# Rescheduling the deferred block products, Strassen-style combines and scratch stores in the FFN loop

A Trainium2 kernel in Tile, reviewed for correctness before it was run.

## The reference

~~~python
import math
import jax, jax.numpy as jnp
from jax import lax
import numpy as np
D_MODEL = 1024
BATCH = 1
SEQ = 256
DEPTH = 2
DEC_BATCH = 1
DEC_SEQ = 512
PAST_LEN = 128
M_HEADS = 4
M_QK_DIM = 256
M_V_DIM = 256
M_CHUNK = 128
M_IN = 2 * M_HEADS * M_QK_DIM + 2 * M_HEADS * M_V_DIM + 4 * M_HEADS
A_HEADS = 16
A_KV_HEADS = 4
A_GROUP = A_HEADS // A_KV_HEADS
A_HEAD_DIM = 64
WINDOW = 128
A_BLOCK = 128
A_SPAN = A_BLOCK + 2 * WINDOW
A_IN = A_HEADS * A_HEAD_DIM + 2 * A_KV_HEADS * A_HEAD_DIM
NUM_BUCKETS = 32
MAX_DISTANCE = 128
D_FF = 2816
CONV_WIDTH = 3
EPS = 1e-6
N_MIXERS = 2
N_MLSTM_LAYERS = (DEPTH + 1) // 2
N_ATTN_LAYERS = DEPTH // 2
kernel_name = 'hybrid_mlstm_swa_convffn_encoder'
def rmsnorm(x, g):
    xf = x.astype(jnp.float32)
    y = xf * lax.rsqrt(jnp.mean(xf * xf, axis=-1, keepdims=True) + EPS)
    return (y * g.astype(jnp.float32)).astype(x.dtype)
def mlstm_scan(q, k, v, ig, lf):
    B, H, S, DK = q.shape
    DV = v.shape[-1]
    nc = S // M_CHUNK
    chunk = lambda t: jnp.moveaxis(t.reshape(B, H, nc, M_CHUNK, *t.shape[3:]), 2, 0)
    xs = (chunk(q), chunk(k), chunk(v), chunk(ig), chunk(lf))
    tril = jnp.tril(jnp.ones((M_CHUNK, M_CHUNK), dtype=bool))
    def step(carry, inp):
        C, n, m = carry
        qc, kc, vc, igc, lfc = inp
        b = jnp.cumsum(lfc, axis=-1)
        log_d = b[..., :, None] - b[..., None, :] + igc[..., None, :]
        log_d = jnp.where(tril, log_d, -jnp.inf)
        m_inter = b + m[..., None]
        m_t = jnp.maximum(jnp.max(log_d, axis=-1), m_inter)
        s = jnp.einsum('bhtd,bhsd->bhts', qc, kc) * jnp.exp(log_d - m_t[..., None])
        w_inter = jnp.exp(m_inter - m_t)[..., None]
        num = jnp.einsum('bhts,bhse->bhte', s, vc) + w_inter * jnp.einsum('bhtd,bhde->bhte', qc, C)
        den = jnp.sum(s, axis=-1, keepdims=True) + w_inter * jnp.einsum('bhtd,bhd->bht', qc, n)[..., None]
        h = num / jnp.maximum(jnp.abs(den), jnp.exp(-m_t)[..., None])
        b_last = b[..., -1]
        log_w = b_last[..., None] - b + igc
        m_new = jnp.maximum(b_last + m, jnp.max(log_w, axis=-1))
        decay = jnp.exp(b_last + m - m_new)
        w = jnp.exp(log_w - m_new[..., None])
        C_new = decay[..., None, None] * C + jnp.einsum('bhs,bhsd,bhse->bhde', w, kc, vc)
        n_new = decay[..., None] * n + jnp.einsum('bhs,bhsd->bhd', w, kc)
        return (C_new, n_new, m_new), h
    init = (jnp.zeros((B, H, DK, DV), jnp.float32), jnp.zeros((B, H, DK), jnp.float32),
            jnp.zeros((B, H), jnp.float32))
    _, hs = lax.scan(step, init, xs)
    return jnp.moveaxis(hs, 0, 2).reshape(B, H, S, DV)
def mlstm_mixer(h, w_in, b_gate, head_g, w_out):
    B, S, _ = h.shape
    qk = M_HEADS * M_QK_DIM
    vw = M_HEADS * M_V_DIM
    proj = h @ w_in
    q = proj[..., :qk]
    k = proj[..., qk:2 * qk]
    v = proj[..., 2 * qk:2 * qk + vw]
    o = proj[..., 2 * qk + vw:2 * qk + 2 * vw]
    gates = (proj[..., 2 * qk + 2 * vw:] + b_gate).astype(jnp.float32).reshape(B, S, 2, 2, M_HEADS)
    gates = jnp.transpose(gates, (2, 3, 0, 4, 1))
    heads = lambda t, d: jnp.transpose(t.reshape(B, S, M_HEADS, d), (0, 2, 1, 3)).astype(jnp.float32)
    qh = heads(q, M_QK_DIM) * (M_QK_DIM ** -0.5)
    kh = heads(k, M_QK_DIM)
    vh = heads(v, M_V_DIM)
    h_fwd = mlstm_scan(qh, kh, vh, gates[0, 0], jax.nn.log_sigmoid(gates[0, 1]))
    rev = lambda t: jnp.flip(t, axis=2)
    h_bwd = rev(mlstm_scan(rev(qh), rev(kh), rev(vh), rev(gates[1, 0]),
                           rev(jax.nn.log_sigmoid(gates[1, 1]))))
    hs = h_fwd + h_bwd
    hs = hs * lax.rsqrt(jnp.mean(hs * hs, axis=-1, keepdims=True) + EPS) * head_g.astype(jnp.float32)[None, :, None, :]
    hs = jnp.transpose(hs, (0, 2, 1, 3)).reshape(B, S, vw).astype(h.dtype)
    return (hs * jax.nn.sigmoid(o)) @ w_out
def t5_bucket(rel):
    nb = NUM_BUCKETS // 2
    max_exact = nb // 2
    ret = jnp.where(rel > 0, nb, 0)
    n = jnp.abs(rel)
    nf = jnp.maximum(n, 1).astype(jnp.float32)
    large = max_exact + (jnp.log(nf / max_exact) / math.log(MAX_DISTANCE / max_exact)
                         * (nb - max_exact)).astype(jnp.int32)
    large = jnp.minimum(large, nb - 1)
    return ret + jnp.where(n < max_exact, n, large)
def swa_mixer(h, w_in, sink, rel_bias, w_out):
    B, S, _ = h.shape
    qw = A_HEADS * A_HEAD_DIM
    kw = A_KV_HEADS * A_HEAD_DIM
    proj = h @ w_in
    q = proj[..., :qw].reshape(B, S, A_KV_HEADS, A_GROUP, A_HEAD_DIM)
    k = proj[..., qw:qw + kw].reshape(B, S, A_KV_HEADS, A_HEAD_DIM)
    v = proj[..., qw + kw:].reshape(B, S, A_KV_HEADS, A_HEAD_DIM)
    k_pad = jnp.pad(k, ((0, 0), (WINDOW, WINDOW), (0, 0), (0, 0)))
    v_pad = jnp.pad(v, ((0, 0), (WINDOW, WINDOW), (0, 0), (0, 0)))
    a_idx = jnp.arange(A_BLOCK)[:, None]
    c_idx = jnp.arange(A_SPAN)[None, :]
    rel = c_idx - WINDOW - a_idx
    band = jnp.abs(rel) <= WINDOW
    bias = jnp.transpose(rel_bias.astype(jnp.float32)[t5_bucket(rel)], (2, 0, 1))
    bias = bias.reshape(A_KV_HEADS, A_GROUP, A_BLOCK, A_SPAN)
    sink_l = sink.astype(jnp.float32).reshape(1, A_KV_HEADS, A_GROUP, 1, 1)
    scale = A_HEAD_DIM ** -0.5
    def block(i):
        qb = lax.dynamic_slice_in_dim(q, i * A_BLOCK, A_BLOCK, axis=1)
        kb = lax.dynamic_slice_in_dim(k_pad, i * A_BLOCK, A_SPAN, axis=1)
        vb = lax.dynamic_slice_in_dim(v_pad, i * A_BLOCK, A_SPAN, axis=1)
        s = jnp.einsum('bqkgd,bckd->bkgqc', qb, kb).astype(jnp.float32) * scale + bias
        key_pos = i * A_BLOCK - WINDOW + jnp.arange(A_SPAN)
        valid = band & ((key_pos >= 0) & (key_pos < S))[None, :]
        s = jnp.where(valid, s, -jnp.inf)
        m = jnp.maximum(jnp.max(s, axis=-1, keepdims=True), sink_l)
        p = jnp.exp(s - m)
        denom = jnp.sum(p, axis=-1, keepdims=True) + jnp.exp(sink_l - m)
        ob = jnp.einsum('bkgqc,bckd->bqkgd', p / denom, vb.astype(jnp.float32))
        return ob.astype(h.dtype)
    outs = lax.map(block, jnp.arange(S // A_BLOCK))
    outs = jnp.moveaxis(outs, 0, 1).reshape(B, S, qw)
    return outs @ w_out
def conv_ffn(h, w_up, conv_w, conv_b, w_down):
    u = h @ w_up
    u = lax.conv_general_dilated(u, conv_w[:, None, :], window_strides=(1,),
                                 padding=((CONV_WIDTH // 2, CONV_WIDTH // 2),),
                                 dimension_numbers=('NWC', 'WIO', 'NWC'),
                                 feature_group_count=2 * D_FF) + conv_b
    g = u[..., :D_FF]
    val = u[..., D_FF:]
    return (jax.nn.silu(g) * val) @ w_down
def trunk(x, c, adaln_w, adaln_b, norm_g, mlstm_w_in, mlstm_b_gate, mlstm_head_g, mlstm_w_out,
          attn_w_in, attn_sink, attn_w_out, rel_bias, ffn_w_up, ffn_conv_w, ffn_conv_b, ffn_w_down,
          final_g):
    for l in range(DEPTH):
        mod = jax.nn.silu(c) @ adaln_w[l] + adaln_b[l]
        sh1, sc1, g1, sh2, sc2, g2 = [t[:, None, :] for t in jnp.split(mod, 6, axis=-1)]
        h = rmsnorm(x, norm_g[l, 0]) * (1 + sc1) + sh1
        if l % N_MIXERS == 0:
            j = l // N_MIXERS
            y = mlstm_mixer(h, mlstm_w_in[j], mlstm_b_gate[j], mlstm_head_g[j], mlstm_w_out[j])
        else:
            j = l // N_MIXERS
            y = swa_mixer(h, attn_w_in[j], attn_sink[j], rel_bias, attn_w_out[j])
        x = x + g1 * y
        h = rmsnorm(x, norm_g[l, 1]) * (1 + sc2) + sh2
        x = x + g2 * conv_ffn(h, ffn_w_up[l], ffn_conv_w[l], ffn_conv_b[l], ffn_w_down[l])
    return rmsnorm(x, final_g)
def setup_inputs(seed: int = 0) -> dict:
    key = jax.random.key(seed)
    ks = jax.random.split(key, 24)
    nrm = lambda k, shape, s: jax.random.normal(k, shape, jnp.float32) * s
    d = D_MODEL
    ig_bias = nrm(ks[6], (N_MLSTM_LAYERS, 2, 1, M_HEADS), 0.1)
    f_bias = 3.0 + 3.0 * jax.random.uniform(ks[7], (N_MLSTM_LAYERS, 2, 1, M_HEADS), jnp.float32)
    b_gate = jnp.concatenate([ig_bias, f_bias], axis=2).reshape(N_MLSTM_LAYERS, 4 * M_HEADS)
    return {
        'x_prompt': nrm(ks[0], (BATCH, SEQ, d), 1.0),
        'x_sample': nrm(ks[1], (DEC_BATCH, DEC_SEQ, d), 1.0),
        'c_prompt': nrm(ks[2], (BATCH, d), 1.0),
        'c_sample': nrm(ks[3], (DEC_BATCH, d), 1.0),
        'adaln_w': nrm(ks[4], (DEPTH, d, 6 * d), 0.5 * d ** -0.5),
        'adaln_b': nrm(ks[5], (DEPTH, 6 * d), 0.02),
        'norm_g': 1.0 + nrm(ks[8], (DEPTH, 2, d), 0.05),
        'mlstm_w_in': nrm(ks[9], (N_MLSTM_LAYERS, d, M_IN), d ** -0.5),
        'mlstm_b_gate': b_gate,
        'mlstm_head_g': 1.0 + nrm(ks[10], (N_MLSTM_LAYERS, M_HEADS, M_V_DIM), 0.05),
        'mlstm_w_out': nrm(ks[11], (N_MLSTM_LAYERS, M_HEADS * M_V_DIM, d), (M_HEADS * M_V_DIM) ** -0.5),
        'attn_w_in': nrm(ks[12], (N_ATTN_LAYERS, d, A_IN), d ** -0.5),
        'attn_sink': nrm(ks[13], (N_ATTN_LAYERS, A_HEADS), 0.5),
        'attn_w_out': nrm(ks[14], (N_ATTN_LAYERS, A_HEADS * A_HEAD_DIM, d), (A_HEADS * A_HEAD_DIM) ** -0.5),
        'rel_bias': nrm(ks[15], (NUM_BUCKETS, A_HEADS), 0.5),
        'ffn_w_up': nrm(ks[16], (DEPTH, d, 2 * D_FF), d ** -0.5),
        'ffn_conv_w': nrm(ks[17], (DEPTH, CONV_WIDTH, 2 * D_FF), CONV_WIDTH ** -0.5),
        'ffn_conv_b': nrm(ks[18], (DEPTH, 2 * D_FF), 0.02),
        'ffn_w_down': nrm(ks[19], (DEPTH, D_FF, d), D_FF ** -0.5),
        'final_g': 1.0 + nrm(ks[20], (d,), 0.05),
    }
def reference(x_prompt, x_sample, c_prompt, c_sample, adaln_w, adaln_b, norm_g, mlstm_w_in,
              mlstm_b_gate, mlstm_head_g, mlstm_w_out, attn_w_in, attn_sink, attn_w_out, rel_bias,
              ffn_w_up, ffn_conv_w, ffn_conv_b, ffn_w_down, final_g):
    y_prompt = trunk(x_prompt, c_prompt, adaln_w, adaln_b, norm_g, mlstm_w_in, mlstm_b_gate,
                     mlstm_head_g, mlstm_w_out, attn_w_in, attn_sink, attn_w_out, rel_bias,
                     ffn_w_up, ffn_conv_w, ffn_conv_b, ffn_w_down, final_g)
    y_sample = trunk(x_sample, c_sample, adaln_w, adaln_b, norm_g, mlstm_w_in, mlstm_b_gate,
                     mlstm_head_g, mlstm_w_out, attn_w_in, attn_sink, attn_w_out, rel_bias,
                     ffn_w_up, ffn_conv_w, ffn_conv_b, ffn_w_down, final_g)
    return (y_prompt, y_sample)
_drawn_inputs = setup_inputs
def setup_inputs(seed=0):
    import zlib
    import numpy as np
    out = dict(_drawn_inputs(seed))
    spreads = {}
    factors = {'mlstm_head_g': 6.641, 'attn_sink': 40.988, 'rel_bias': 2.807, 'ffn_conv_b': 7.192}
    for name, (base, spread) in spreads.items():
        noise = np.random.default_rng([zlib.crc32(name.encode()), seed]).standard_normal(out[name].shape)
        drawn = base * np.exp(spread * noise) if base else spread * noise
        out[name] = __import__('jax').numpy.asarray(drawn.astype(out[name].dtype))
    for name, factor in factors.items():
        out[name] = (out[name] * factor).astype(out[name].dtype)
    return out
~~~

## The kernel before

This version passed the check below.

Parts that the change does not touch are left out, as marked.

~~~python
from contextlib import ExitStack, contextmanager, nullcontext
from itertools import chain
import numpy as np
import concourse.bacc as bacc
import concourse.bass as bass
import concourse.tile as tile
from concourse import mybir
from concourse.bass_utils import run_bass_kernel_spmd
F32 = mybir.dt.float32
R = mybir.dt.float32r
AF = mybir.ActivationFunctionType
ALU = mybir.AluOpType
P = 128
D = 1024
KC = D // P
T = 768
SEQS = ((256, 768), (0, 256))
SAMPLE, PROMPT = (256, 768, 0), (0, 256, 1)
RANGES = ((256, 512, 0), (512, 768, 0), PROMPT)
H = T // 2
HALVES = ((0, H, None), (H, T, None))
GAP = 4
TG = T + GAP
DEPTH = 2
FF = 2816
FC = FF // P
NPART = FC // 2
SOLO = 2
NBLK = 8
EPS = 1e-6
LAG = 3
GROUP = 3
AHEAD = 6
HELD = float("inf")
BIG = 1.0e30
WINDOW = 128
NG = 0
AB = NG + 32
CW = AB + 96
CB = CW + 264
HG = CB + 88
FG = HG + 8
SK = FG + 8
BG = SK + 16
CT = BG + 2
NCST = CT + 16
ID = 0
MF = ID + P
MB = MF + P
OH = MB + P
NKC = OH + 512
U_MIN = 0
U_MOUT = 16
U_AIN = 20
U_AOUT = 26
U_FFN = 30
N_UNITS = U_FFN + DEPTH * NPART * 3
PAIRED = (0, 4, 1, 5, 2, 6, 3, 7)
def col(t):
    return t + (GAP if t >= 256 else 0)
def pieces(c0, c1):
    return [(max(c0, s0), min(c1, s1), q) for q, (s0, s1) in enumerate(SEQS) if max(c0, s0) < min(c1, s1)]
class Norm:
# ... lines 64 to 74 left out
    def square(self, c):
# ... lines 76 to 79 left out
        if 2 <= len(self.sums) and self.count < KC - self.on_pe:
            acc = self.sums[0]
            self.adds.tensor_tensor(acc, acc, self.sums.pop(), ALU.add)
        self.count += 1
    count = 0
# ... lines 85 to 96 left out
    def stages(self):
# ... lines 98 to 101 left out
        if pm is not None:
            self.begin(KC)
        else:
            pm = net.pa()
            for b in range(nb):
                for i, sq in enumerate(self.sums):
                    net.mm(pm[:, 2 * b : 2 * b + 2], sq[:, b * P : (b + 1) * P], net.inv, i == 0, i == len(self.sums) - 1)
        r = net.nt.tile([P, nb], F32, tag="nr", name=net.nm("nr"), bufs=3)
        mean = pm[:, : 2 * nb].rearrange("p (b s) -> p b s", s=2)[:, :, 0]
        if self.last:
            nc.scalar.activation(r, mean, AF.Copy, bias=EPS)
        else:
            nc.vector.tensor_scalar(r, mean, EPS, None, ALU.add)
        nc.gpsimd.tensor_tensor(r, r, net.mhalf[:, :nb], ALU.pow)
# ... lines 116 to 125 left out
class Net:
    def __init__(self, tc, ctx, io):
        self.tc, self.nc, self.io = tc, tc.nc, io
        pool = lambda n, **k: ctx.enter_context(tc.tile_pool(name=n, bufs=1, **k))
# ... lines 130 to 134 left out
        self.psp = pool("psum", space=bass.MemoryType.PSUM)
        self.dp = pool("scratch", space=bass.MemoryType.DRAM)
        self.turn = 0
        self.n = 0
# ... lines 139 to 173 left out
    def banks(self, fixed):
        with self.tc.tile_pool(name="ps", bufs=1, space=bass.MemoryType.PSUM, reuse_waits="tile") as self.pb:
            self.bank = [self.pb.tile([P, 512], F32, name=self.nm("ps")) for _ in range(4)] if fixed else None
            yield
    def ps(self):
        if self.bank is None:
            return self.pb.tile([P, 512], F32, tag="ps", name=self.nm("ps"), bufs=4)
        self.turn += 1
        return self.bank[self.turn % 4]
    def pa(self):
        return self.psp.tile([P, 512], F32, tag="pa", name=self.nm("pa"), bufs=4)
    def slab(self, shape, dt=F32):
        return self.big.tile(shape, dt, tag="slab", name=self.nm("slab"), bufs=6)
    def tmp(self, shape, dt=F32):
        return self.nt.tile(shape, dt, tag="nt", name=self.nm("nt"), bufs=8)
    def cst(self, col, n=1):
        return self.cstt[:, col : col + n]
    def mm(self, out, lhsT, rhs, start, stop):
        self.nc.tensor.matmul(out, lhsT, rhs, start=start, stop=stop)
    def fp_copy_split(self, hi, lo, src, scale=None):
        nc = self.nc
        if scale is None:
            nc.scalar.copy(hi, src)
            return nc.vector.tensor_tensor(lo, src, hi.bitcast(F32), ALU.subtract)
        else:
            nc.scalar.activation(hi, src, AF.Copy, scale=scale)
            return nc.vector.scalar_tensor_tensor(lo, src, scale, hi.bitcast(F32), ALU.mult, ALU.subtract)
    def raw(self, src):
        t = self.stg.tile([P, 1024], F32, tag="raw", name=self.nm("raw"), bufs=5)
        self.nc.sync.dma_start(t, src)
        return t
    def load(self, u, h):
        return self.raw(self.io["w"][u, :, h * 1024 : (h + 1) * 1024])
    def split(self, src):
        hi = self.stg.tile([P, 1024], R, tag="whi", name=self.nm("whi"), bufs=3)
        lo = self.stg.tile([P, 1024], R, tag="wlo", name=self.nm("wlo"), bufs=3)
        self.fp_copy_split(hi, lo, src)
        return hi, lo
    def halves(self, u):
        for h in range(2):
            yield h, self.early.pop((u, h), None) or self.split(self.load(u, h))
    def ahead(self, u, h):
        self.early[u, h] = self.split(self.load(u, h))
    def step(self, gen, n=1):
        for _ in range(n):
            next(gen, None)
    def gemmT(self, w, q):
        for o in self.gemmT_steps(w, q):
            pass
        self.tick((5.2, 2.6)[q])
        return o
    def gemmT_steps(self, w, q, bank=None):
        s0, s1 = SEQS[q]
        wh, wl = (t.rearrange("p (k m) -> p k m", k=KC) for t in w)
        o = (bank or self.ps())[:, : s1 - s0]
        for k in range(KC):
            ah, al = self.hh[:, k, s0:s1], self.hl[:, k, s0:s1]
# ... lines 231 to 234 left out
    def window(self, items):
        bank = {}
        for rng in RANGES:
            self.ready(rng)
            c0, c1, q = rng
            s0, s1 = SEQS[q]
            for i, (w, consume) in enumerate(items):
                if (i, q) not in bank:
                    bank[i, q] = self.pa() if q else self.ps()
                wh, wl = (t.rearrange("p (k m) -> p k m", k=KC) for t in w)
                o = bank[i, q][:, c0 - s0 : c1 - s0]
                for k in range(KC):
                    ah, al = self.hh[:, k, c0:c1], self.hl[:, k, c0:c1]
# ... lines 248 to 251 left out
                if c1 == s1:
                    consume(q, bank[i, q][:, : s1 - s0])
    def gemmN(self, u, evac):
        ws = []
# ... lines 256 to 267 left out
    def setup(self):
        nc, io, cp = self.nc, self.io, self.cp
        self.cstt = cp.tile([P, NCST], F32, name="cstt")
        nc.sync.dma_start(self.cstt, io["cst"])
        self.kct = cp.tile([P, 3 * P], F32, name="kct")
        nc.sync.dma_start(self.kct[:, :P], io["kc"][:, :P])
        self.ident = self.kct[:, ID : ID + P]
        self.ones = cp.tile([P, P], F32, name="ones")
        nc.vector.memset(self.ones, 1.0)
        self.inv = cp.tile([P, 2], F32, name="inv")
        nc.vector.memset(self.inv, 1.0 / D)
        self.mhalf = cp.tile([P, 8], F32, name="mhalf")
        nc.vector.memset(self.mhalf, -0.5)
        self.silc = cp.tile([P, KC, 32], F32, name="silc")
# ... lines 282 to 285 left out
        self.mod = [cp.tile([P, 48, 2], F32, name=f"mod{l}") for l in range(DEPTH)]
        self.gain = [[cp.tile([P, KC, 2], F32, name=f"gain{l}{i}") for i in range(2)] for l in range(DEPTH)]
        self.zh = self.hp.tile([P, 4, 4, H], R, name="zh")
        self.zl = self.hp.tile([P, 4, 4, H], R, name="zl")
        flat = lambda z: z.rearrange("p a b c -> p (a b c)").rearrange("p (k t) -> p k t", k=KC)
        self.hh, self.hl = flat(self.zh), flat(self.zl)
    def load_x(self, src, ranges=RANGES, xt=None):
        xt = xt or [self.slab([P, 4, T]) for _ in range(2)]
        for c0, c1, _ in ranges:
            for i in range(2):
                self.nc.sync.dma_start(xt[i][:, :, c0:c1], src[:, 4 * i : 4 * i + 4, c0:c1])
        return xt
    def save_x(self, xt, dst, rng):
        c0, c1, _ = rng
        for i in range(2):
            self.nc.sync.dma_start(dst[:, 4 * i : 4 * i + 4, c0:c1], xt[i][:, :, c0:c1])
    def adaln(self, l, th):
        nc = self.nc
        hold = None
        def fetch(i):
# ... lines 306 to 312 left out
            if z == 0:
                hold = self.slab([P, 3, 1024])
            nc.sync.dma_start(hold[:, z], src)
            return hold[:, z]
        ps = self.ps()
# ... lines 318 to 327 left out
        sb = self.stg.tile([P, 2, 256], F32, tag="raw", name=self.nm("sb"), bufs=5)
# ... lines 329 to 352 left out
    def adaln_g(self, l, grp):
# ... lines 354 to 360 left out
        for k in range(0, KC, 2):
            with self.tc.manual_schedule(engines={mybir.EngineType.PE}):
                for z in (1, 0):
                    for g in range(4):
# ... lines 365 to 372 left out
        sb = self.stg.tile([P, 2, P], F32, tag="raw", name=self.nm("sb"), bufs=5)
# ... lines 374 to 391 left out
    def adaln_v(self, l, pool):
# ... lines 393 to 400 left out
        for grp, k in rows:
            if k == 0:
                acc = pool.tile([P, 2, 1024], F32, tag="ada", name=self.nm("ada"), bufs=1)
# ... lines 404 to 421 left out
            sb = self.stg.tile([P, 2, 256], F32, tag="raw", name=self.nm("sb"), bufs=5)
# ... lines 423 to 481 left out
    def resid(self, xt, o, l, gc, c, rng):
        c0, c1, q = rng
        x = xt[c // 4][:, c % 4, c0:c1]
        self.nc.vector.scalar_tensor_tensor(x, o, self.mod[l][:, gc + c, q : q + 1], x, ALU.mult, ALU.add)
    def out_proj(self, u0, act, xt, l, apply):
        def tiles():
            kept = []
# ... lines 489 to 526 left out
    def mlstm(self, pool, gw, xt):
        nc, io = self.nc, self.io
        T6 = T // P
        G = 36
        A = self.slab([P, 4, T])
        B = self.slab([P, 4, T])
# ... lines 533 to 569 left out
        md = self.dp.tile([G, T], F32, name="mrows")
        nc.sync.dma_start(md, M)
        aT = pool.tile([P, T6, G], F32, name="aT")
        eT = pool.tile([P, T6, G], F32, name="eT")
# ... lines 574 to 579 left out
        for h in range(4):
# ... lines 581 to 622 left out
            for q, (s0, s1) in enumerate(SEQS):
                n = (s1 - s0) // P
                for j in range(n):
                    kj = s0 // P + j
                    ks = slice(kj * P, (kj + 1) * P)
                    S = self.pa()[:, : s1 - s0]
# ... lines 629 to 634 left out
                    E = pool.tile([P, 640], F32, tag="E", name=self.nm("E"), bufs=2)
# ... lines 636 to 646 left out
                    if q == 0:
                        t = [pool.tile([P, 640], R, tag="PT", name=self.nm("PT"), bufs=8) for _ in range(2)]
# ... lines 649 to 665 left out
            ss = pool.tile([P, T6], F32, tag="ss", name=self.nm("ss"), bufs=2)
            for q, (s0, s1) in enumerate(SEQS):
# ... lines 668 to 670 left out
                for i in range(n):
                    ti = s0 // P + i
                    hs = pool.tile([P, 256], F32, tag="hs", name=self.nm("hs"), bufs=4)
                    hq.append(hs)
                    dn = pool.tile([P, 2], F32, tag="dn", name=self.nm("dn"), bufs=4)
# ... lines 676 to 693 left out
                    sq = pool.tile([P, 256], F32, tag="sq", name=self.nm("sq"), bufs=1)
# ... lines 695 to 712 left out
        for u in range(4):
            for c, w in self.halves(U_MIN + 12 + u):
                ch = 2 * u + c
                for q, (s0, s1) in enumerate(SEQS):
                    o = self.gemmT(w, q)
                    self.step(self.fill)
                    sg = pool.tile([P, s1 - s0], F32, tag="E", name=self.nm("sg"), bufs=2)
# ... lines 720 to 723 left out
    def swa(self, pool):
        nc, io = self.nc, self.io
        self.turn = 3
        oh = pool.tile([33, 512], F32, tag="t", name="oh", bufs=4)
        nc.sync.dma_start(oh, io["kc"][0:33, OH : OH + 512])
        rb = pool.tile([33, 16], F32, name="rb")
# ... lines 730 to 764 left out
        bs = pool.tile([16, 512], F32, tag="t", name="bs", bufs=4)
        nc.scalar.activation(bs, pb, AF.Copy, scale=-1.0)
        nsk = pool.tile([P, 16], F32, name="nsk")
        nc.vector.tensor_scalar(nsk, self.cst(SK, 16), -1.0, None, ALU.mult)
        bd = self.dp.tile([16, 512], F32, name="brow")
        nc.sync.dma_start(bd, bs)
        v = pool.tile([P, T // P, 256], F32, name="vn")
# ... lines 772 to 813 left out
        def scores(b):
            j, kv = b.j, b.j // 2
            if j not in bias:
                bias[j] = []
                for e in range(2):
                    bt = pool.tile([P, 384], F32, tag="bt", name=self.nm("bt"), bufs=3)
# ... lines 820 to 827 left out
            K = b.K
            b.t = t = pool.tile([P, 2, 386], F32, tag="t", name=self.nm("t"), bufs=4)
            nc.scalar.copy(t[:, :, K : K + 1], nsk[:, 2 * j : 2 * j + 2].unsqueeze(2))
            st = pool.tile([P, 6], F32, tag="st", name=self.nm("st"), bufs=6)
            low, sm, rd = (st[:, 2 * z : 2 * z + 2] for z in range(3))
            for e in range(2):
                S = self.pa()[:, :K]
# ... lines 835 to 849 left out
        def flip(b):
            b.pt = pool.tile([P, 2, 384], F32, tag="pt", name=self.nm("pt"), bufs=5)
# ... lines 852 to 882 left out
        done = 0
        with self.tc.manual_schedule(engines={mybir.EngineType.PE}):
            for x in range(nb + LAG + 1):
                while done < min(113, AHEAD + (x + 1) * (113 - AHEAD) // 40) + max(0, 14 * (x - 40) // 10):
# ... lines 887 to 897 left out
    def quarter(self, i):
# ... lines 899 to 901 left out
        if i < 6:
            return [[y(z)[:, 4 * i - 8 + k] for k in range(4)] for z in (self.zh, self.zl)]
        return self.b22
    def combined(self, l, i, pool):
        nc = self.nc
        one = lambda dt: pool.tile([P, H], dt, tag="bq", name=self.nm("bq"), bufs=8)
# ... lines 908 to 920 left out
        def apply(x, pr, rng):
# ... lines 922 to 927 left out
            (_, _, q), = pieces(*rng[:2])
            held = self.slab([P, KC, H])
            stt = nc.vector.scalar_tensor_tensor
            sh = lambda c: self.mod[l][:, 24 * i + c, q : q + 1]
            dsh = pool.tile([P, 4], F32, name="dsh")
            nc.vector.tensor_tensor(
                dsh, self.mod[l][:, 24 * i + 4 : 24 * i + 8, q], self.mod[l][:, 24 * i : 24 * i + 4, q], ALU.subtract
            )
            def scale(c):
                stt(held[:, c], x(c), self.gain[l][i][:, c, q : q + 1], pr, ALU.mult, ALU.mult)
            late = []
            def put_late(j, k, src):
# ... lines 940 to 943 left out
            def flush():
                while late:
                    nc.vector.tensor_tensor(*late.pop(), ALU.subtract)
            for k in range(4):
                scale(k)
                stt(full[k], held[:, k], sh(k), full[k], ALU.add, ALU.subtract)
                put_late(self.T1, k, full[k])
                yield HELD
# ... lines 952 to 956 left out
            for k in range(4):
                stt(full[k], held[:, 4 + k], sh(4 + k), full[k], ALU.add, ALU.subtract)
                put_late(self.T2, k, full[k])
                yield HELD
            for k in range(4):
                nc.vector.tensor_tensor(full[4 + k], full[4 + k], full[k], ALU.subtract)
                put_late(self.T4, k, full[4 + k])
                yield HELD
            self.b22 = [[one(R) for _ in range(4)] for _ in range(2)]
            for k in range(4):
                hi, lo = self.b22[0][k], self.b22[1][k]
                nc.scalar.activation(hi, held[:, 4 + k], AF.Identity, bias=sh(4 + k))
                flush()
                stt(lo, held[:, 4 + k], sh(4 + k), hi.bitcast(F32), ALU.add, ALU.subtract)
            yield HELD
            for k in range(4):
                stt(held[:, k], held[:, 4 + k], dsh[:, k : k + 1], held[:, k], ALU.add, ALU.subtract)
                put_late(self.T3, k, held[:, k])
                yield HELD
            flush()
# ... lines 977 to 990 left out
    def evict(self, r, o):
        for p0, p1, _ in pieces(0, H):
            self.nc.scalar.copy(r[:, col(p0) : col(p0) + p1 - p0], o[:, p0:p1])
    def outset(self, o, w, r1):
        part = lambda i: [t[:, 512 * i : 512 * (i + 1)] for t in w]
        self.quarters(o, part(0), self.B11, True)
        self.nc.scalar.copy(r1[:, col(H) :], o)
        yield
        self.quarters(o, part(1), self.B21, False)
        self.evict(r1, o)
    def pair(self, pool, u, bank, rows, rest=False, behind=None):
        nc = self.nc
        r1, r2 = rows
        rb, ra = (self.load(u, h) for h in (1, 0))
        q = [t[:, 512 * i : 512 * (i + 1)] for t in (ra, rb) for i in range(2)]
        tt = nc.gpsimd.tensor_tensor
        with self.tc.issue_after(self.summed.ins) if self.summed else nullcontext():
            tt(q[2], q[2], q[3], ALU.add)
        if not rest:
            wa = self.split(ra)
        tt(q[0], q[2], q[0], ALU.subtract)
        tt(q[1], q[1], q[0], ALU.subtract)
        s1h, s1l = (pool.tile([P, 512], R, tag=t, name=self.nm(t), bufs=1) for t in ("s1h", "s1l"))
        part = lambda w, i: [t[:, 512 * i : 512 * (i + 1)] for t in w]
        fork = r1[:, col(H) :]
        if not rest:
            fork = a = bank(0)
            self.quarters(a, part(wa, 0), self.B11, True)
        self.fp_copy_split(s1h, s1l, q[2])
        self.summed = tt(q[2], q[3], q[0], ALU.subtract)
        wc = self.split(ra)
        e, b = bank(1), bank(2)
        fork = nc.scalar.copy(b, fork)
        with self.tc.issue_after(fork.ins):
            wb = self.split(rb)
        p5 = self.tmp([P, H])
# ... lines 1027 to 1029 left out
        if not rest:
            fifth()
        self.quarters(b, part(wc, 0), self.T2, False)
        d = bank(3)
        fork = nc.scalar.copy(d, b)
        if behind:
            with self.tc.issue_after(fork.ins):
                behind()
        if rest:
            fifth()
        else:
            self.quarters(a, part(wa, 1), self.B21, False)
            self.evict(r1, a)
        self.quarters(d, part(wb, 0), self.T3, False)
        u3 = self.tmp([P, H])
        nc.scalar.copy(u3, d)
        self.quarters(b, part(wc, 1), self.B22, False)
        nc.vector.tensor_tensor(r1[:, col(H) :], b, p5, ALU.add)
        nc.vector.tensor_tensor(r2[:, col(H) :], e, u3, ALU.add)
        self.quarters(d, part(wb, 1), self.T4, False)
        self.evict(r2, d)
    def blocked(self, l, xt, u, yd, xf):
        nc = self.nc
        w = self.io["w"]
        sd = [self.dp.tile([NBLK // 2, P, 1024], F32, name=f"sd{l}{i}") for i in range(2)]
        def given(i):
            return lambda k: w[u + 3 * k : u + 3 * k + 4 : 3, :, 512 * i : 512 * (i + 1)].rearrange("k p c -> p k c")
        def saved(i):
            return lambda k: sd[i][k // 2].rearrange("p (k c) -> p k c", k=2)
        a11, a12, a21, a22 = (given(i) for i in range(4))
        gp, tt = nc.gpsimd.tensor_tensor, nc.vector.tensor_tensor
        stream = [
            (6, a21, a22, gp, ALU.add, 0),
            (0, a11, None, None, None, None),
            (2, a12, None, None, None, None),
            (4, saved(0), a11, gp, ALU.subtract, 1),
            (1, a11, a21, tt, ALU.subtract, None),
            (3, a12, saved(1), tt, ALU.subtract, None),
            (5, a22, None, None, None, None),
        ]
        K = range(NBLK)
        parts, ys = {}, {}
        def fetch(i, some=(0, 1, 2)):
# ... lines 1073 to 1075 left out
            if i not in ys:
                ys[i] = self.slab([P, NBLK - 1, H])
            for j in some:
                k, n = ((0, 4), (4, 2), (6, 1))[j]
                nc.sync.dma_start(ys[i][:, k : k + n], yd[j][:, :, z].rearrange("k p t -> p k t"))
        def raw(src):
            t = self.stg.tile([P, 1024], F32, tag="raw", name=self.nm("raw"), bufs=5)
            nc.sync.dma_start(t.rearrange("p (k c) -> p k c", k=2), src)
            return t
        def ready(i):
# ... lines 1086 to 1088 left out
            for k in K:
# ... lines 1090 to 1096 left out
                y = [self.tmp([P, H], R) for _ in range(2)]
                self.fp_copy_split(*y, ys[i][:, k] if k < K[-1] else self.final[:, z])
                parts[i, k] = [t[:, 512 * (k % 2) : 512 * (k % 2 + 1)] for t in wt], y
        fetch(0, (0, 1))
# ... lines 1101 to 1104 left out
        X = [self.pa()[:, :H] for _ in range(4)]
        Y = [self.bank[c][:, :H] for c in range(4)]
# ... lines 1107 to 1121 left out
        ready(0)
        xt[:] = self.load_x(xf)
        for i, (o, order, start, done) in enumerate(steps):
            ready(i + 1)
            fetch(i + 2)
            with self.tc.manual_schedule(engines={mybir.EngineType.PE}):
                for c, k in order:
                    (wh, wl), (yh, yl) = parts[i, k]
# ... lines 1130 to 1133 left out
                    if k == K[-1]:
                        done(c)
    def prepare(self, u0):
        flat = [z.rearrange("p j k t -> p (j k t)") for z in (self.zh, self.zl)]
        place = lambda j: [z[:, j : j + 1024] for z in flat]
        wa, ahead = place(0), [place(12 * H), place(4 * H)]
        for to, u in zip((wa, *ahead), (u0 + 1, u0 + 3, u0 + 4)):
            self.fp_copy_split(*to, self.load(u, 0))
        return wa, ahead
    def head(self, u0, last_tile, pool, urows, mark, early):
# ... lines 1144 to 1147 left out
        s1 = [
            [pool.tile([P, 512], R, tag=t, name=self.nm(t), bufs=1) for t in ("s1h", "s1l")],
            [spare[:, 512 * z : 512 * (z + 1)] for z in range(2)],
        ]
        rows = [[urows[0][:, 2 * i + j] for j in range(2)] for i in range(2)]
        ra, rb = [None] * 2, [None] * 2
        ra[0], rb[0] = (self.load(u0, h) for h in range(2))
        ra[1], rb[1] = (self.load(u0 + 1, h) for h in range(2))
        q = [[t[:, 512 * i : 512 * (i + 1)] for t in ab for i in range(2)] for ab in zip(ra, rb)]
        wa, wc, wb = [None, wa2], [None] * 2, [None] * 2
        fixed = lambda i: self.bank[i][:, :H]
        banks = [[fixed(i) for i in (1, 2, 3)]]
        for t in banks[0][1:]:
            mark(t)
        def sums(i):
            tt = nc.vector.tensor_tensor
            s2, s4, s1_, a22 = q[i]
            tt(s1_, s1_, a22, ALU.add)
            nc.scalar.copy(s1[i][0], s1_)
            tt(s2, s1_, s2, ALU.subtract)
            tt(s4, s4, s2, ALU.subtract)
            tt(s1[i][1], s1_, s1[i][0].bitcast(F32), ALU.subtract)
            tt(s1_, a22, s2, ALU.subtract)
        def split(src, to=None):
            hi, lo = to or (self.stg.tile([P, 1024], R, tag=t, name=self.nm(t), bufs=3) for t in ("whi", "wlo"))
            nc.scalar.copy(hi, src)
            return (hi, lo), lambda: nc.vector.tensor_tensor(lo, src, hi.bitcast(F32), ALU.subtract)
        tt = nc.vector.tensor_tensor
        p5, u3 = ([self.tmp([P, H]) for _ in range(2)] for _ in range(2))
        wa[0] = self.split(ra[0])
        sums(0)
# ... lines 1179 to 1182 left out
        step = lambda n=1: [next(norm, None) for _ in range(n)]
        first = self.outset(fixed(0), wa[0], rows[0][0])
        next(first)
        step()
# ... lines 1187 to 1190 left out
        pa = lambda: self.pa()[:, :H]
        second = self.outset(pa(), wa[1], rows[1][0])
        next(second)
        step()
# ... lines 1195 to 1201 left out
        next(fourth)
        fork = lambda i: nc.scalar.copy(banks[i][1], rows[i][0][:, col(H) :])
        fork(0)
        step()
# ... lines 1206 to 1219 left out
        (e, b, d), (e2, b2, d2) = banks
        (r1, r2), (r3, r4) = rows
        second_half = lambda r: r[:, col(H) :]
        self.quarters(b, part(wc[0], 0), self.T2, False)
        step(2)
# ... lines 1225 to 1235 left out
        self.quarters(d, part(wb[0], 0), self.T3, False)
        act = nc.scalar.copy(u3[0], d)
        self.quarters(d2, part(wb[1], 0), self.T3, False, low)
        dve = tt(second_half(r1), b, p5[0], ALU.add)
        nc.scalar.copy(u3[1], d2)
        tt(second_half(r2), e, u3[0], ALU.add)
        tt(second_half(r3), b2, p5[1], ALU.add)
        self.quarters(d, part(wb[0], 1), self.T4, False)
        self.evict(r2, d)
        tt(second_half(r4), e2, u3[1], ALU.add)
        self.quarters(d2, part(wb[1], 1), self.T4, False)
        self.evict(r4, d2)
        return act.ins, dve.ins
    def ffn(self, l, xt, pool, last_tile, apply, keep=None):
        nc = self.nc
        u0 = U_FFN + l * NPART * 3
        self.summed = None
        early = self.prepare(u0)
        next(last_tile)
        urows = [self.slab([P, 4, TG]) for _ in range(2)]
        for urow in urows:
            nc.gpsimd.memset(urow[:, :, 256 : 256 + GAP], 0.0)
        behind = []
        later = {}
        def chained(*fs):
            return lambda: [f() for f in fs if f]
        def conv(u, y, ch):
            cb = self.cst(CB + l * 44 + ch)
            w = lambda tap: self.cst(CW + (l * 44 + ch) * 3 + tap)
            nc.scalar.activation(y, u, AF.Identity, bias=cb, scale=w(1))
            stt = nc.vector.scalar_tensor_tensor
            stt(y[:, 1:], u[:, :-1], w(0), y[:, 1:], ALU.mult, ALU.add)
            stt(y[:, :-1], u[:, 1:], w(2), y[:, :-1], ALU.mult, ALU.add)
        held = []
        def silu(yrow):
            for j in range(2):
                nc.scalar.activation(yrow[:, j], yrow[:, j], AF.Silu)
        yd = [self.dp.tile([n, P, 7, H], F32, name=f"yd{l}{n}") for n in (4, 2, 1)]
        def operands(yrow, k):
            s = self.slab([P, 7, H])
            for j in range(2):
                row = s[:, 2 * j : 2 * j + 2].rearrange("p z t -> p (z t)")
                for p0, p1, _ in pieces(0, T):
                    b = slice(col(p0), col(p0) + p1 - p0)
                    nc.gpsimd.tensor_tensor(row[:, p0:p1], yrow[:, 2 + j, b], yrow[:, j, b], ALU.mult)
            def combine():
                b11, t3, b21, b22, t2, t4, t1 = (s[:, z] for z in range(7))
                tt = nc.vector.tensor_tensor
                tt(t3, b22, t3, ALU.subtract)
                tt(t2, b11, t3, ALU.add)
                tt(t1, b22, t2, ALU.subtract)
                tt(t4, b21, t2, ALU.subtract)
                if k < NBLK - 1:
                    nc.sync.dma_start(yd[k // 2 - 1][k % 2] if k > 3 else yd[0][k], s)
                else:
                    self.final = s
            later[SOLO + k + 2, 0] = combine
        def product(yrow, g):
            for j in range(2):
                y = yrow[:, 2 + j]
                nc.gpsimd.tensor_tensor(y, y, yrow[:, j], ALU.mult)
                self.fp_copy_split(g[:, 0, j], g[:, 1, j], y)
        def up(p):
            urow = urows[0] if p == 0 else urows[1]
            fixed = lambda i: self.bank[i][:, :H]
            if p == 0:
                eng = mybir.EngineType
                self.ready(HALVES[0])
                with self.tc.manual_schedule(engines={eng.PE, eng.Activation, eng.DVE}):
                    behind[:] = self.head(u0, last_tile, pool, urows, mark, early)
            yrow = self.slab([P, 4, TG])
            g = None if SOLO <= p < SOLO + NBLK else self.slab([P, 2, 2, TG], R)
            for i in range(2):
                if p:
                    rows = [urow[:, 2 * i + j] for j in range(2)]
                    with ExitStack() as order:
                        then = [f for f in (held.pop() if held else None, later.pop((p, i), None)) if f]
                        for ins in behind[2 * i :] if p == 1 else ():
                            order.enter_context(self.tc.issue_after(ins))
                        other = p == i == 1
                        bank = lambda j: self.pa()[:, :H] if j == 1 and other else fixed(j)
                        self.pair(pool, u0 + 3 * p + i, bank, rows, p == 1, lambda: [f() for f in then])
                for j in range(2):
                    conv(urow[:, 2 * i + j], yrow[:, 2 * i + j], i * FC + 2 * p + j)
                if i == 0:
                    held.append(lambda: silu(yrow))
                    if p == NPART - 1:
                        next(tail)
            if g is None:
                later[p + 1, 1] = chained(later.get((p + 1, 1)), lambda: operands(yrow, p - SOLO))
            elif p:
                product(yrow, g)
            else:
                gate = held.pop()
                held.append(lambda: (gate(), product(yrow, g)))
            return g
        def mark(t):
            hi, _ = self.quarter(self.B11)
            self.mm(t, hi[0][:, :P], hi[0], True, True)
        def down(p, g):
            ws = (w for _, w in self.halves(u0 + 3 * p + 2))
            chunk = lambda w, i: [t[:, 512 * i : 512 * (i + 1)] for t in w]
            def tile(w, c, rng):
                s0, s1, _ = rng
                o = self.pa()[:, : s1 - s0]
                cs = slice(c % 4 * P, (c % 4 + 1) * P)
                for i in range(2):
                    wh, wl = chunk(w, i)
                    gh, gl = (g[:, z, i, col(s0) : col(s0) + s1 - s0] for z in range(2))
                    self.mm(o, wh[:, cs], gh, i == 0, False)
                    self.mm(o, wh[:, cs], gl, False, False)
                    self.mm(o, wl[:, cs], gh, False, i == 1)
                self.resid(xt, o, l, 40, c, rng)
            if p < NPART - 1:
                for h, w in enumerate(ws):
                    for rng in SAMPLE, PROMPT:
                        for c in range(4 * h, 4 * h + 4):
                            tile(w, c, rng)
                return
            ws = list(ws)
            for rng in RANGES:
                final = keep is None and rng is RANGES[-1]
                norm = Norm(
                    self, xt, rng, apply, KC if final else 2, final,
                    None if keep is not None else nc.vector, 0.0 if keep is None or rng is RANGES[-1] else 1.3,
                )
                for c in range(KC):
                    tile(ws[c // 4], c, rng)
                    norm.square(c)
                    if final and c > 1:
                        norm.begin(c - 1)
                    self.tick(0.65)
                if keep is not None:
                    self.save_x(xt, keep, rng)
                self.start(rng, norm.stages())
        xf = self.dp.tile([P, KC, T], F32, name=f"xf{l}")
        tail = self.blocked(l, xt, u0 + 3 * SOLO + 2, yd, xf)
        prev = None
        for p in range(NPART):
            if p == NPART - 1:
                next(tail)
            g = up(p)
            if prev is not None:
                down(*prev)
            if p == SOLO:
                later[p + 2, 1] = chained(later.get((p + 2, 1)), lambda: [self.save_x(xt, xf, rng) for rng in RANGES])
            prev = (p, g) if g is not None else None
        later.pop((NPART, 0))()
        for _ in tail:
            pass
        down(*prev)
    def run(self):
        tc = self.tc
        self.setup()
        with self.banks(False), tc.tile_pool(name="mlstm", bufs=1) as pool:
            act = self.first(pool)
        xs = self.dp.tile([P, KC, T], F32, name="xs")
        for l in range(DEPTH):
            with self.banks(True):
                if l == 1:
                    with tc.tile_pool(name="swa", bufs=1, reuse_waits="tile") as pool:
                        act = self.swa(pool)
                self.block(l, act, xs)
        self.advance(RANGES[-1])
        for rng in RANGES:
            self.ready(rng)
    def block(self, l, act, xs):
        with self.tc.tile_pool(name="ffn", bufs=1, reuse_waits="tile") as pool:
            self.yh = pool.tile([P, 2, 4, H], R, name="yh")
            self.yl = pool.tile([P, 2, 4, H], R, name="yl")
# ... lines 1406 to 1409 left out
    def first(self, pool):
        x = self.io["x"]
        xt = self.load_x(x, RANGES[:1])
        ada = self.adaln(0, 0)
        steps = lambda n: [next(ada, None) for _ in range(n)]
        Norm(self, xt, RANGES[0], self.scaled).run()
        steps(4)
        self.load_x(x, RANGES[1:2], xt)
        steps(2)
        Norm(self, xt, RANGES[1], self.scaled).run()
        self.graw = self.raw(self.io["wg"])
        steps(2)
        gates = self.split(self.graw)
        for rng in RANGES[:2]:
            self.modulate(xt, rng, 0, 0)
        self.fillp = chain(*(self.adaln_g(0, grp) for grp in range(2, 6)))
# ... lines 1426 to 1439 left out
def _buckets():
    out = np.zeros(511, np.int64)
    edges = [8, 12, 16, 23, 32, 46, 64, 91]
    for i in range(511):
        rel = i - 255
        n = abs(rel)
        b = n if n < 8 else 7 + sum(n >= e for e in edges)
        out[i] = b + (16 if rel > 0 else 0)
    return out
def _shape_constants():
# ... lines 1450 to 1460 left out
def _pack(inp):
# ... lines 1462 to 1483 left out
    for h in range(4):
        for i in range(3):
            f = _unit_N if i == 2 else _unit_T
            w[U_MIN + 3 * h + i] = f(wi[:, i * D + h * 256 : i * D + (h + 1) * 256])
        w[U_MIN + 12 + h] = _unit_T(wi[:, 3 * D + h * 256 : 3 * D + (h + 1) * 256])
# ... lines 1489 to 1502 left out
    for l in range(DEPTH):
        for p in range(NPART):
            u = U_FFN + (l * NPART + p) * 3
            w[u] = _unit_T(inp["ffn_w_up"][l][:, p * 256 : (p + 1) * 256])
            w[u + 1] = _unit_T(inp["ffn_w_up"][l][:, FF + p * 256 : FF + (p + 1) * 256])
# ... lines 1508 to 1512 left out
def build(arr):
    from contextlib import ExitStack
    nc = bacc.Bacc("TRN2", target_bir_lowering=False, num_devices=1, dynamic_dma_scratch_size=1024)
    io = {
        n: nc.dram_tensor(f"in_{n}_dram", a.shape, mybir.dt.from_np(a.dtype), kind="ExternalInput").ap()
        for n, a in arr.items()
    }
    io["y"] = nc.dram_tensor("out_0_dram", (P, KC, T), F32, kind="ExternalOutput").ap()
    with tile.TileContext(nc, schedule_with_timeline_sim=True) as tc, ExitStack() as ctx:
        Net(tc, ctx, io).run()
    return nc
# ... lines 1524 to 1533 left out
~~~

## The change

The change replaces chained closures with explicit stages for the eight blocked FFN parts. The Pool products are queued behind a pair's last Pool sum, and the DVE combines behind that pair's last addition. The store to DRAM scratch follows the weight load of the next part's second pair. Saving the residual moves one pair earlier, so that its two slabs are free before the second product slab is needed.

~~~diff
--- before.py
+++ after.py
@@ -199,9 +199,9 @@
             nc.scalar.activation(hi, src, AF.Copy, scale=scale)
             return nc.vector.scalar_tensor_tensor(lo, src, scale, hi.bitcast(F32), ALU.mult, ALU.subtract)
     def raw(self, src):
         t = self.stg.tile([P, 1024], F32, tag="raw", name=self.nm("raw"), bufs=5)
-        self.nc.sync.dma_start(t, src)
+        self.loaded = self.nc.sync.dma_start(t, src)
         return t
     def load(self, u, h):
         return self.raw(self.io["w"][u, :, h * 1024 : (h + 1) * 1024])
     def split(self, src):
@@ -1044,9 +1044,9 @@
         u3 = self.tmp([P, H])
         nc.scalar.copy(u3, d)
         self.quarters(b, part(wc, 1), self.B22, False)
         nc.vector.tensor_tensor(r1[:, col(H) :], b, p5, ALU.add)
-        nc.vector.tensor_tensor(r2[:, col(H) :], e, u3, ALU.add)
+        self.added = nc.vector.tensor_tensor(r2[:, col(H) :], e, u3, ALU.add)
         self.quarters(d, part(wb, 1), self.T4, False)
         self.evict(r2, d)
     def blocked(self, l, xt, u, yd, xf):
         nc = self.nc
@@ -1256,10 +1256,9 @@
         for urow in urows:
             nc.gpsimd.memset(urow[:, :, 256 : 256 + GAP], 0.0)
         behind = []
         later = {}
-        def chained(*fs):
-            return lambda: [f() for f in fs if f]
+        moves = {}
         def conv(u, y, ch):
             cb = self.cst(CB + l * 44 + ch)
             w = lambda tap: self.cst(CW + (l * 44 + ch) * 3 + tap)
             nc.scalar.activation(y, u, AF.Identity, bias=cb, scale=w(1))
@@ -1269,28 +1268,39 @@
         held = []
         def silu(yrow):
             for j in range(2):
                 nc.scalar.activation(yrow[:, j], yrow[:, j], AF.Silu)
+        xf = self.dp.tile([P, KC, T], F32, name=f"xf{l}")
         yd = [self.dp.tile([n, P, 7, H], F32, name=f"yd{l}{n}") for n in (4, 2, 1)]
         def operands(yrow, k):
             s = self.slab([P, 7, H])
             for j in range(2):
                 row = s[:, 2 * j : 2 * j + 2].rearrange("p z t -> p (z t)")
                 for p0, p1, _ in pieces(0, T):
                     b = slice(col(p0), col(p0) + p1 - p0)
                     nc.gpsimd.tensor_tensor(row[:, p0:p1], yrow[:, 2 + j, b], yrow[:, j, b], ALU.mult)
-            def combine():
-                b11, t3, b21, b22, t2, t4, t1 = (s[:, z] for z in range(7))
-                tt = nc.vector.tensor_tensor
-                tt(t3, b22, t3, ALU.subtract)
-                tt(t2, b11, t3, ALU.add)
-                tt(t1, b22, t2, ALU.subtract)
-                tt(t4, b21, t2, ALU.subtract)
-                if k < NBLK - 1:
-                    nc.sync.dma_start(yd[k // 2 - 1][k % 2] if k > 3 else yd[0][k], s)
-                else:
-                    self.final = s
-            later[SOLO + k + 2, 0] = combine
+            return s
+        def combine(s):
+            b11, t3, b21, b22, t2, t4, t1 = (s[:, z] for z in range(7))
+            tt = nc.vector.tensor_tensor
+            tt(t3, b22, t3, ALU.subtract)
+            tt(t2, b11, t3, ALU.add)
+            tt(t1, b22, t2, ALU.subtract)
+            tt(t4, b21, t2, ALU.subtract)
+        def store(s, k):
+            nc.sync.dma_start(yd[k // 2 - 1][k % 2] if k > 3 else yd[0][k], s)
+        def gather(yrow, k):
+            with self.tc.issue_after(self.summed.ins):
+                s = operands(yrow, k)
+            with self.tc.issue_after(self.added.ins):
+                combine(s)
+            if k == NBLK - 1:
+                self.final = s
+            else:
+                later[SOLO + k + 2, 1] = lambda: store(s, k)
+        def put_by():
+            for rng in RANGES:
+                self.save_x(xt, xf, rng)
         def product(yrow, g):
             for j in range(2):
                 y = yrow[:, 2 + j]
                 nc.gpsimd.tensor_tensor(y, y, yrow[:, j], ALU.mult)
@@ -1308,22 +1318,26 @@
             for i in range(2):
                 if p:
                     rows = [urow[:, 2 * i + j] for j in range(2)]
                     with ExitStack() as order:
-                        then = [f for f in (held.pop() if held else None, later.pop((p, i), None)) if f]
                         for ins in behind[2 * i :] if p == 1 else ():
                             order.enter_context(self.tc.issue_after(ins))
                         other = p == i == 1
                         bank = lambda j: self.pa()[:, :H] if j == 1 and other else fixed(j)
-                        self.pair(pool, u0 + 3 * p + i, bank, rows, p == 1, lambda: [f() for f in then])
+                        self.pair(pool, u0 + 3 * p + i, bank, rows, p == 1, held.pop() if held else None)
+                    if (p, i) in moves:
+                        gather(*moves.pop((p, i)))
+                    if (p, i) in later:
+                        with self.tc.issue_after(self.loaded.ins):
+                            later.pop((p, i))()
                 for j in range(2):
                     conv(urow[:, 2 * i + j], yrow[:, 2 * i + j], i * FC + 2 * p + j)
                 if i == 0:
                     held.append(lambda: silu(yrow))
                     if p == NPART - 1:
                         next(tail)
             if g is None:
-                later[p + 1, 1] = chained(later.get((p + 1, 1)), lambda: operands(yrow, p - SOLO))
+                moves[p + 1, 1] = yrow, p - SOLO
             elif p:
                 product(yrow, g)
             else:
                 gate = held.pop()
@@ -1367,9 +1381,8 @@
                     self.tick(0.65)
                 if keep is not None:
                     self.save_x(xt, keep, rng)
                 self.start(rng, norm.stages())
-        xf = self.dp.tile([P, KC, T], F32, name=f"xf{l}")
         tail = self.blocked(l, xt, u0 + 3 * SOLO + 2, yd, xf)
         prev = None
         for p in range(NPART):
             if p == NPART - 1:
@@ -1377,11 +1390,10 @@
             g = up(p)
             if prev is not None:
                 down(*prev)
             if p == SOLO:
-                later[p + 2, 1] = chained(later.get((p + 2, 1)), lambda: [self.save_x(xt, xf, rng) for rng in RANGES])
+                later[p + 2, 0] = put_by
             prev = (p, g) if g is not None else None
-        later.pop((NPART, 0))()
         for _ in tail:
             pass
         down(*prev)
     def run(self):
~~~

## The check

The check is the build for the chip, then a run in the instruction-level simulator with its race detector on. The run must end, and the outputs must be finite and agree with the reference within bounds. The ways it can end:

A. it passes
B. a data race: two accesses to the same memory (SBUF, PSUM or DRAM) that nothing orders, a PSUM bank conflict among them
C. a semaphore race: a wait that different increments can meet, or an increment or clear that is not ordered with a wait and can change what the wait sees
D. deadlock or hang: instructions wait on each other for ever, whether the build finds the cycle, the simulator stops, or the run times out
E. NaN or inf turns up in an output or on the way
F. wrong values: finite, but they differ from the reference by more than the check allows
G. a read of memory that was never written or still holds another tile's data, or an access out of bounds
H. the build refuses the kernel: no space, an operand or instruction that the hardware rules do not allow, or a check of the builder such as low-precision accumulation
I. the chip stops the program with an error

## The review, before the run

**Keys and trips.** Blocked parts are p = 2..9, so k = 0..7. `moves[p + 1, 1]` covers (3,1)..(10,1), and each entry is popped once. `later[SOLO + k + 2, 1]` gives stores at (4,1)..(10,1) for k = 0..6. `put_by` sits alone at (4,0). No key is left over, and k = 7 sets `self.final` in (10,1), before the final `for _ in tail`.

**Operands.** `silu(yrow)` still runs as `behind` of pair (p,1). Both convs of part p precede `gather` at (p+1,1). `combine` is the same arithmetic on the same seven planes. RAW from Pool to DVE to DMA on `s` goes through tile tracking. Safe.

**Handles.** `self.summed`, `self.added` and `self.loaded` are all set inside the pair that precedes their use. The new NoSync edges point only backwards in code order, so they make no cycle by themselves.

**Slabs (six).**
- At (3,1): two xt, urow, yrow2, yrow3, s0 make six.
- At (4,1): s1 would be a seventh, but `put_by` at (4,0) lets the xt pair go.
- From p = 5: urow, two yrows, s(k-1), s(k) make five.
- At p = 10: urow, yrow9, s6, ys[0], yrow10 make five. If ys[1] is also fetched there, s7 waits for s6's store. That store waits for its load and an earlier combine, and not for s7, so it can go first.

**Residual.** `down(1)` finishes in trip 2 and `put_by` runs in trip 4. `xf` is only declared earlier. Safe.

**Scratch `yd`: the least trusted place.** The writer is `store`, and the readers are the `fetch` calls in the generator `blocked`. Its resumption points are unchanged: once before `up(10)`, once in `up(10)` at the end of i == 0, and the rest after the loop.

- The first resumption runs `fetch(0, (0, 1))`, which reads yd[0] and yd[1], k = 0..5. The k = 5 store is now at (9,1), still before it. Safe.
- For k = 6, `yd[k // 2 - 1][k % 2]` is yd[2][0]. The old code stored it in pair (10,0), just before the second `next(tail)`. The new key is `later[SOLO + k + 2, 1]` = (10,1), one pair after that resumption.

The four lines of `blocked` after the first fetch are not shown, but the visible code constrains them. `ready(0)` uses `self.final`, which at the second resumption is not yet this layer's, so two yields must come before it. The loop calls `ready(i + 1)` and `fetch(i + 2)`, so the third piece of fetch 0 and all of fetch 1 must also be issued beforehand. Two yields and these two fetches fill four lines. Whichever fetch stands between the yields reads yd[2]: `fetch(0, (2,))` by selection, `fetch(1)` by its default `some=(0, 1, 2)`. Keeping k = 6 in its own tile, and resuming right after (10,0), also fits a design that reads that block there.

On that reading, the DMA from yd[2] is traced before any write to yd[2]. Dependency tracking sees a read and then a later write, so it can order the store after the fetch but cannot supply the data. The names `yd{l}{n}` are per layer, so no earlier contents help. ys[·][:, 6] would come from never-written scratch. This would be refused as an unwritten read, or appear as NaN in `fp_copy_split`.

The one escape is hidden lines whose middle section does not touch yd[2], for instance both fetches after the second yield.

**Rest.** PSUM banks, matmul start/stop flags, shapes and dtypes are untouched. The DMA engines page of the Trainium skill says that two DMAs on one queue are not ordered in completion. Store-then-fetch therefore relies on tracked waits, which exist only when the store is traced first. Numerics are unchanged.

Chances: A 23%, B 3%, C 1%, D 8%, E 12%, F 4%, G 45%, H 3%, I 1%.

Forecast: G

## The result

The version produced NaN or inf.

~~~text
NonfiniteError: yd01_5143 has 49152 nan elements, 100%
~~~

## The repair

A later version passed the same check. Against the failing version:

~~~diff
--- before.py
+++ after.py
@@ -1094,19 +1094,18 @@
                     if keep is not None:
                         nc.gpsimd.dma_start(sd[keep][k // 2], r)
                     wt = self.split(r)
                 y = [self.tmp([P, H], R) for _ in range(2)]
                 self.fp_copy_split(*y, ys[i][:, k] if k < K[-1] else self.final[:, z])
                 parts[i, k] = [t[:, 512 * (k % 2) : 512 * (k % 2 + 1)] for t in wt], y
         fetch(0, (0, 1))
         yield
         fetch(0, (2,))
-        yield
         fetch(1)
         X = [self.pa()[:, :H] for _ in range(4)]
         Y = [self.bank[c][:, :H] for c in range(4)]
         def add(c, c0, o):
             for p0, p1, q in pieces(c0, c0 + H):
                 self.resid(xt, o[:, p0 - c0 : p1 - c0], l, 40, c, (p0, p1, q))
         late = [(c, k) for k in K[:-2] for c in range(4)] + [(c, k) for c in range(4) for k in K[-2:]]
         soon = [(c, k) for c in range(4) for k in K[:2]] + [(c, k) for k in K[2:] for c in range(4)]
         steps = [
@@ -1271,19 +1270,19 @@
                 nc.scalar.activation(yrow[:, j], yrow[:, j], AF.Silu)
         xf = self.dp.tile([P, KC, T], F32, name=f"xf{l}")
         yd = [self.dp.tile([n, P, 7, H], F32, name=f"yd{l}{n}") for n in (4, 2, 1)]
         def operands(yrow, k):
             s = self.slab([P, 7, H])
             for j in range(2):
                 row = s[:, 2 * j : 2 * j + 2].rearrange("p z t -> p (z t)")
                 for p0, p1, _ in pieces(0, T):
                     b = slice(col(p0), col(p0) + p1 - p0)
-                    nc.gpsimd.tensor_tensor(row[:, p0:p1], yrow[:, 2 + j, b], yrow[:, j, b], ALU.mult)
+                    self.summed = nc.gpsimd.tensor_tensor(row[:, p0:p1], yrow[:, 2 + j, b], yrow[:, j, b], ALU.mult)
             return s
         def combine(s):
             b11, t3, b21, b22, t2, t4, t1 = (s[:, z] for z in range(7))
             tt = nc.vector.tensor_tensor
             tt(t3, b22, t3, ALU.subtract)
             tt(t2, b11, t3, ALU.add)
             tt(t1, b22, t2, ALU.subtract)
             tt(t4, b21, t2, ALU.subtract)
         def store(s, k):
@@ -1327,20 +1326,18 @@
                     if (p, i) in moves:
                         gather(*moves.pop((p, i)))
                     if (p, i) in later:
                         with self.tc.issue_after(self.loaded.ins):
                             later.pop((p, i))()
                 for j in range(2):
                     conv(urow[:, 2 * i + j], yrow[:, 2 * i + j], i * FC + 2 * p + j)
                 if i == 0:
                     held.append(lambda: silu(yrow))
-                    if p == NPART - 1:
-                        next(tail)
             if g is None:
                 moves[p + 1, 1] = yrow, p - SOLO
             elif p:
                 product(yrow, g)
             else:
                 gate = held.pop()
                 held.append(lambda: (gate(), product(yrow, g)))
             return g
         def mark(t):
~~~

## Which parts matter

Each of these was run through the same check:

- only the part of the repair at lines 1280 to 1280 (from `nc.gpsimd.tensor_tensor(row[:, p0:p1], yrow[:, 2 + j, b], yrow[:, j, b`) of the failing version: produced NaN or inf, as before
- only the part of the repair at lines 1336 to 1337 (from `if p == NPART - 1:`) of the failing version: passed the check

## Why

The reader of `yd[2]` is issued before its only writer. The order follows from which pair of trip p = 10 each one belongs to.

**Who writes.** `yd` has three DRAM tiles, with n = 4, 2 and 1. Block k = 6 goes to `yd[k // 2 - 1][k % 2]` = `yd[2][0]`, which is the whole of the last tile.
- Block 6 comes from part p = 8, since k = p - `SOLO`, so `moves[9, 1]` holds it.
- `gather` at (9,1) puts the store under `later[SOLO + k + 2, 1]` = (10,1).
- It therefore runs in the i == 1 pass of `up(10)`.

**Who reads.** The repair diff prints the generator's start: `fetch(0, (0, 1))`, `yield`, `fetch(0, (2,))`, `yield`, `fetch(1)`.
- The first resumption, before `up(10)`, stops at the first yield.
- The second is `next(tail)` under `if p == NPART - 1:`, at the end of the i == 0 pass. It runs `fetch(0, (2,))`, which reads `yd[2][:, :, z]` into `ys[0]`.
- The (10,1) store comes one pass later.

Tile sees the read first and the write after it. It can only hold the write back, so the read finds scratch that nothing has written, and the simulator fills that with NaN.

**The message fits.** `yd01` is `f"yd{l}{n}"` with l = 0, n = 1, the tile of block 6 in the first layer. One plane of it is 1 × 128 × 384 = 49152 elements, all NaN. `fetch(1)` also reads that tile, but it runs after the loop and so after the store.

The old code kept the store under `later[SOLO + k + 2, 0]` = (10,0). That ran inside pair (10,0), just before the same `next(tail)`. The change moved the store one pass later and left the resumption where it was. The other blocks are safe: k = 5 is stored at (9,1), before the first resumption.

**The repair.** Deleting `if p == NPART - 1:` / `next(tail)` inside `up` is what removes the fault, and that part alone passed the check. The generator then waits at its first yield until `for _ in tail`, after `up(10)` has issued the store. The fetch becomes an ordinary read after a write that Tile tracks. This is a cure, not a silenced check.

- Dropping the second `yield` is tidying once that call is gone, because `for _ in tail` passes through it anyway. Dropping it while keeping the call would still let `fetch(0, (2,))` run in the i == 0 pass (not run).
- `self.summed = nc.gpsimd.tensor_tensor(row[:, p0:p1], ...` only changes what later Pool sums queue behind. Alone it failed with NaN as before.

Keying block 6's store to (10,0) should also restore the order (not run). The evidence does not settle what the later fetch costs in time. It also does not show layer 1 failing, though the same code runs there and the check stopped in layer 0.

## On a chip

Yes. The load would bring whatever bytes the DRAM scratch held into `ys[0][:, 6]`, and block 6's share of that step would be computed from them, wrong unless they happened to hold the right values, with nothing in the kernel to report it. This rests on the issue order in the code; what the scratch would hold on a chip is not shown.

## The review in hindsight

The review named the cause and chose another letter. The deciding step was comparing each store's new key with each resumption of `blocked`: "The new key is `later[SOLO + k + 2, 1]` = (10,1), one pair after that resumption." It singled out k = 6 and `yd[2]`, and cleared k = 5 by the same count.

It also worked out the four lines it could not see as two yields and two fetches, with `fetch(0, (2,))` as a candidate between the yields. The repair diff shows exactly that.

The flaw is in the last step. It wrote "This would be refused as an unwritten read, or appear as NaN in `fp_copy_split`" and then gave G 45% and E 12%. Never-written memory holds NaN in the simulator, and the printed message reports the read of `yd[2]` by that NaN. `yd[2]` of layer 0 was a float32 DRAM tile, freshly declared under its own name and not yet written at that read, and the report was NaN. The tool named the DRAM tile itself, not a later consumer.

## What to carry to other kernels

When a store is moved to a later slot in a hand-written schedule, list every reader of its destination with the trip and pass in which it is issued, generator resumptions included, and compare the two orders for each block. Check the last stored block first: here one pass separated the store from the prefetch. Tracked dependencies follow the order in which the code creates the instructions, so a read created before its write gets no wait for the data. In the simulator such a read of float32 DRAM scratch meets the NaN fill when nothing has written that memory.
